# Transformer layers: gated FFNs with stick-breaking, forgetting and memory attention

A Trainium2 kernel in Tile, and a series of changes to it. Each change is traced through the code, then its result is given.

Each layer runs a gated FFN, a mixing block with three attention branches and a second gated FFN, with float32 values split into high and low F32R parts for the PE. PE work is kept as generator jobs in `Q`; `weave` emits job steps, up to a limit, during the waits of a `Sub` chain that does the residual addition and RMS norm per 256-token half. `Norm` sums squares into `acc`, keeps the last slice apart in `last`, and `rstd` overwrites `acc` with the reciprocal root. A deferred `Sub` hands unnormalised `us` to the FFN, which multiplies by `acc` in `hidden`; a non-deferred one multiplies in `normed`. Tile orders accesses by emission order and shares slots by tag: 5 for `f32t`, 6 for `v`, 4 for `u`, 4 PSUM banks each for `mm` and `z`.

## The inputs

The reference program's inputs, by name, type and shape:

~~~text
x: float32 [1, 512, 1024]
mem: float32 [1, 256, 1024]
ffn1_pre_g: float32 [2, 1024]
ffn1_post_g: float32 [2, 1024]
ffn1_w_gate: float32 [2, 1024, 2816]
ffn1_w_up: float32 [2, 1024, 2816]
ffn1_w_down: float32 [2, 2816, 1024]
mix_pre_g: float32 [2, 1024]
mix_post_g: float32 [2, 1024]
w_in: float32 [2, 1024, 3592]
b_forget: float32 [2, 8]
mem_norm_g: float32 [1024]
w_mem_kv: float32 [2, 1024, 1024]
w_gate: float32 [2, 1024, 3072]
b_gate: float32 [2, 3072]
w_br_sb: float32 [2, 512, 1024]
w_br_fox: float32 [2, 512, 1024]
w_br_mem: float32 [2, 512, 1024]
w_out: float32 [2, 1024, 1024]
ffn2_pre_g: float32 [2, 1024]
ffn2_post_g: float32 [2, 1024]
ffn2_w_gate: float32 [2, 1024, 2816]
ffn2_w_up: float32 [2, 1024, 2816]
ffn2_w_down: float32 [2, 2816, 1024]
~~~

## The kernel

This version passes the check below. Parts that the changes do not touch are left out, as marked.

~~~python
import math
from contextlib import ExitStack
import concourse.bass as bass
import concourse.tile as tile
from concourse import mybir
from concourse.masks import make_identity
from concourse._compat import with_exitstack
F32 = mybir.dt.float32
F32R = mybir.dt.float32r
BF16 = mybir.dt.bfloat16
AF = mybir.ActivationFunctionType
ALU = mybir.AluOpType
AX = mybir.AxisListType
PSUM = bass.MemoryType.PSUM
P = 128
EPS = 1e-6
@with_exitstack
def kernel_body(
    ctx: ExitStack,
    tc: tile.TileContext,
    x: bass.AP,
    mem: bass.AP,
# ... lines 23 to 45 left out
):
    nc = tc.nc
    _, S, D = x.shape
    M = mem.shape[1]
    L = w_in.shape[0]
    NT = S // P
    ND = D // P
    MT = M // P
    HD = 64
    NP = 4
    NH = 8
    HEAD_ROWS = ((slice(0, HD), slice(HD, P), 0), (slice(HD, P), slice(0, HD), 1))
    NMH = 4
    FF_CHUNKS = (6, 8, 8)
    TRI = (0, 512, 896, 1152)
    TRIW = 1408
    QLO = (0, 128, 256, 256)
    cst = ctx.enter_context(tc.tile_pool(name="cst", bufs=1))
    sb = ctx.enter_context(tc.tile_pool(name="sb", bufs=1))
    ps = ctx.enter_context(tc.tile_pool(name="ps", bufs=1, space=PSUM))
    nc.scalar.preload_act_table_set("natural_log_exp_and_others")
    ident = cst.tile([P, P], F32, name="ident")
    make_identity(nc, ident)
    ident16 = cst.tile([P, P], BF16, name="ident16")
    mean_w = cst.tile([P, P], F32, name="mean_w")
    nc.vector.memset(mean_w[:], 1.0 / D)
    eps_t = cst.tile([P, 1], F32, name="eps_t")
    nc.vector.memset(eps_t[:], EPS)
    one_t = cst.tile([P, 1], F32, name="one_t")
    nc.vector.memset(one_t[:], 1.0)
    negones = cst.tile([P, P], F32R, name="negones")
    negtri = cst.tile([P, P], F32R, name="negtri")
    causal16 = cst.tile([P, P], BF16, name="causal16")
    strict16 = cst.tile([P, P], BF16, name="strict16")
    sel = cst.tile([104, NH], F32R, name="sel")
    def tmp(name):
        return sb.tile([P, S], F32, tag="f32t", bufs=5, name=name)
    BUFS = {"u": 4, "v": 6, "q": 2, "k": 2, "o": 8, "tri": 2, "raw": 2, "rs": 1, "wh": 4, "wl": 4, "f": 4}
    def stile(shape, tag, name, dt=F32R):
        return sb.tile(shape, dt, tag=tag, bufs=BUFS[tag], name=name)
    def blk(tag, name):
        return stile([P, 2, S], tag, name)
    def pbank(tag, name):
        return ps.tile([P, S], F32, tag=tag, bufs=4, name=name)
    gain_srcs = (ffn1_pre_g, ffn1_post_g, mix_pre_g, mix_post_g, ffn2_pre_g, ffn2_post_g)
    LD = L * ND
    gains = cst.tile([P, 6, L, ND], F32, name="gains")
    memg = cst.tile([P, ND], F32, name="memg")
    nbgate = cst.tile([P, L, 3 * ND], F32, name="nbgate")
    bfor = cst.tile([104, L], F32, name="bfor")
    vec0 = cst.tile([LD, P], F32, name="vec0")
    nc.sync.dma_start(vec0[:], gain_srcs[0].rearrange("l (d p) -> (l d) p", p=P))
    def first_gain():
        pt = pbank("z", "vec0_t")
        nc.tensor.transpose(pt[:, 0:LD], vec0[:], ident[0:LD, 0:LD])
        nc.scalar.copy(gains[:, 0].rearrange("p l d -> p (l d)"), pt[:, 0:LD])
# ... lines 102 to 117 left out
    def more_constants():
        nc.vector.tensor_copy(ident16[:], ident[:])
        t0 = tmp("c0")
        nc.vector.memset(t0[:, :P], -1.0)
        nc.vector.tensor_copy(negones[:], t0[:, :P])
        nc.gpsimd.affine_select(out=t0[:, P:2 * P], in_=t0[:, :P], pattern=[[-1, P]], compare_op=ALU.is_ge,
                                fill=0.0, base=0, channel_multiplier=1)
        nc.vector.tensor_copy(negtri[:], t0[:, P:2 * P])
        nc.vector.memset(t0[:, 2 * P:3 * P], 0.0)
        nc.gpsimd.affine_select(out=t0[:, 3 * P:], in_=t0[:, 2 * P:3 * P], pattern=[[-1, P]], compare_op=ALU.is_ge,
                                fill=-1e30, base=0, channel_multiplier=1)
        nc.vector.tensor_copy(causal16[:], t0[:, 3 * P:])
        nc.gpsimd.affine_select(out=t0[:, 3 * P:], in_=t0[:, 2 * P:3 * P], pattern=[[1, P]], compare_op=ALU.is_gt,
                                fill=-1e30, base=0, channel_multiplier=-1)
        nc.vector.tensor_copy(strict16[:], t0[:, 3 * P:])
        t1 = tmp("c1")
        nc.vector.memset(t1[:104, :8], 0.0)
        for c in (0, 32, 64, 96):
            nc.vector.tensor_scalar(t1[c:c + 8, :8], ident[c:c + 8, c:c + 8], -1.0, None, ALU.mult)
        nc.vector.tensor_copy(sel[:], t1[:104, :8])
        nc.vector.memset(bfor[:], 0.0)
        with nc.allow_non_contiguous_dma(reason="small vectors"):
            for c in (0, 32, 64, 96):
                nc.gpsimd.dma_start(bfor[c:c + 8, :], b_forget.rearrange("l h -> h l"))
    HALVES = (slice(0, S // 2), slice(S // 2, S))
    FULL = slice(0, S)
    def halves_of(c):
        return [h for h in HALVES if c.start <= h.start < c.stop]
    def split(h_ap, l_ap, src, scale=None):
        if scale is None:
            nc.scalar.copy(h_ap, src)
            nc.vector.tensor_tensor(l_ap, src, h_ap.bitcast(F32), ALU.subtract)
        else:
            nc.scalar.activation(h_ap, src, AF.Copy, scale=scale)
            nc.vector.scalar_tensor_tensor(l_ap, src, scale, h_ap.bitcast(F32), ALU.mult, ALU.subtract)
    def log1p_exp(t, z, bias=0.0):
        nc.scalar.activation(t, z, AF.Exp, bias=bias)
        nc.vector.tensor_scalar(t, t, 2.0 ** 62, None, ALU.min)
        nc.scalar.activation(t, t, AF.Ln, bias=one_t[:t.shape[0]])
    def sigmoid_neg(t, z, bias):
        log1p_exp(t, z, bias=bias)
        nc.vector.scalar_tensor_tensor(t, z, bias, t, ALU.add, ALU.max)
        nc.scalar.activation(t, t, AF.Exp, scale=-1.0)
    def mm3(pt, lh, ll, rh, rl, start, stop, free=False):
        nc.tensor.matmul(pt, lh, rh, start=start, stop=False, skip_group_check=free)
        nc.tensor.matmul(pt, lh, rl, start=False, stop=False, skip_group_check=free)
        nc.tensor.matmul(pt, ll, rh, start=False, stop=stop, skip_group_check=free)
# ... lines 165 to 175 left out
    def pair_act(ts):
        return lambda k, c=FULL: (ts[k // 2][:, k % 2, 0, c], ts[k // 2][:, k % 2, 1, c])
    def list_act(ts):
        return lambda k, c=FULL: (ts[k][:, 0, c], ts[k][:, 1, c])
    PE_US = 1 / 2370.0
    class Unit:
        def __init__(self, src, k0, nk, c0, ncol, name, scale=None):
            self.tags = ("wh", "wl")
            self.src, self.k0, self.nk, self.c0, self.ncol, self.name, self.scale = src, k0, nk, c0, ncol, name, scale
            self.h = None
        def load(self):
            if self.h is not None:
                return
            shape = [P, self.nk, self.ncol]
            raw = stile(shape, "raw", "raw_" + self.name, F32)
            nc.sync.dma_start(raw[:], self.src[self.k0 * P:(self.k0 + self.nk) * P, self.c0:self.c0 + self.ncol]
                              .rearrange("(k p) c -> p k c", p=P))
            if isinstance(self.tags, str):
                both = stile([P, 2] + shape[1:], self.tags, "w_" + self.name)
                self.h, self.l = both[:, 0], both[:, 1]
            else:
                self.h = stile(shape, self.tags[0], "wh_" + self.name)[:]
                self.l = stile(shape, self.tags[1], "wl_" + self.name)[:]
            split(self.h, self.l, raw[:], scale=self.scale)
    def wpair(src, ktiles, c0, name, scale=None):
        return [Unit(src, k, min(4, ktiles - k), c0, 256, f"{name}_{k}", scale) for k in range(0, ktiles, 4)]
    class Queue:
        AHEAD = 4
        def __init__(self):
            self.jobs, self.at, self.gen, self.hold = [], 0, None, False
        def add(self, units, run):
            self.jobs.append((units, run))
            return len(self.jobs)
        def step(self, limit):
            while True:
                if self.gen is None:
                    if self.at >= limit:
                        return None
                    for un in self.jobs[self.at][0]:
                        un.load()
                    if not self.hold:
                        self.load_ahead()
                    self.gen = self.jobs[self.at][1]()
                for us_ in self.gen:
                    return us_
                self.gen = None
                self.at += 1
        def load_ahead(self, n=AHEAD):
            ahead, i = 0, self.at + 1
            while i < len(self.jobs) and ahead < n:
                for un in self.jobs[i][0]:
                    un.load()
                    ahead += 1
                i += 1
            self.hold = False
        def until(self, n):
            while self.step(n) is not None:
                pass
        def weave(self, chain, limit, later=None):
            t = 0.0
            for kind, us_ in chain:
                if kind == "pe":
                    t += us_
                    continue
                if kind == "open":
                    limit = later
                    continue
                if kind == "load":
                    self.load_ahead(us_)
                    continue
                ready = t + us_
                while t < ready:
                    dt = self.step(limit)
                    t = ready if dt is None else t + dt
    Q = Queue()
    def newton_rstd(r, nt, ms):
        nc.scalar.activation(r, ms, AF.Ln, bias=eps_t[:])
        nc.scalar.activation(r, r, AF.Exp, scale=-0.5)
        nc.vector.scalar_tensor_tensor(nt, ms, EPS, r, ALU.add, ALU.mult)
        nc.vector.scalar_tensor_tensor(nt, nt, -0.5, r, ALU.mult, ALU.mult)
        nc.vector.scalar_tensor_tensor(r, nt, 1.5, r, ALU.add, ALU.mult)
    class Norm:
        def __init__(self, name, tag=None):
            self.name, self.last = name, {}
            self.acc = stile([P, S], tag, "acc_" + name, F32) if tag else tmp("acc_" + name)
        def square(self, d, src, c):
            if d == 0:
                nc.scalar.square(self.acc[:, c], src)
                return
            sq = tmp(f"sq_{self.name}_{d}_{c.start}")
            nc.scalar.square(sq[:, c], src)
            self.accumulate(d, sq[:, c], c)
        def square2(self, i, src, c):
            n = c.stop - c.start
            sq = tmp(f"sq_{self.name}_{i}_{c.start}")
            s2 = sq[:, :2 * n].rearrange("p (e q) -> p e q", e=2)
            nc.scalar.square(s2, src)
            if i == 0:
                nc.gpsimd.tensor_tensor(self.acc[:, c], s2[:, 0], s2[:, 1], ALU.add)
            else:
                for e in range(2):
                    self.accumulate(2 * i + e, s2[:, e], c)
        def accumulate(self, d, sq, c):
            if d == ND - 1:
                self.last[c.start] = sq
            else:
                nc.gpsimd.tensor_tensor(self.acc[:, c], self.acc[:, c], sq, ALU.add)
        def rstd(self, c):
            pt = pbank("z", f"ms_{self.name}_{c.start}")
            nc.tensor.matmul(pt[:, c], mean_w[:], self.acc[:, c], start=True, stop=False)
            nc.tensor.matmul(pt[:, c], mean_w[:], self.last[c.start], start=False, stop=True)
            r = self.acc[:, c]
            newton_rstd(r, tmp(f"nt_{self.name}_{c.start}")[:, c], pt[:, c])
            return r.unsqueeze(1).broadcast_to([P, 2, c.stop - c.start])
    hT = []
    hsave = nc.dram_tensor("hsave", (ND // 2, P, 2, S), F32, kind="Internal").ap()
    def new_h(name):
        hT[:] = [stile([P, 2, S], "o", f"h{name}_{i}", F32) for i in range(ND // 2)]
    def new_f(name):
        return [stile([P, 2, S], "f", f"{name}_{i}", F32) for i in range(ND // 2)]
    class Sub:
        def __init__(self, name, g_post, g_pre, deferred=False):
            self.name, self.g_post, self.g_pre, self.deferred = name, g_post, g_pre, deferred
            self.us, self.turned = [], {}
        def begin(self):
            self.fs, self.nrm = new_f("f" + self.name), Norm("f" + self.name)
# ... lines 302 to 306 left out
        def alloc(self):
            if not self.us:
                self.nxt = Norm("h" + self.name, "rs" if self.deferred else None)
                self.us = [stile([P, 2, 2, S], "u", f"us_{self.name}_{i}") for i in range(ND // 2)]
        def pre_h(self, i, c):
            for e in range(2):
                nc.scalar.activation(self.us[i][:, e, 0, c], hT[i][:, e, c], AF.Copy,
                                     scale=self.g_pre[:, 2 * i + e:2 * i + e + 1])
        def pre_l(self, i, c):
            for e in range(2):
                nc.vector.scalar_tensor_tensor(self.us[i][:, e, 1, c], hT[i][:, e, c],
                                               self.g_pre[:, 2 * i + e:2 * i + e + 1],
                                               self.us[i][:, e, 0, c].bitcast(F32), ALU.mult, ALU.subtract)
        def residual(self, c):
            r = self.nrm.rstd(c)
            yield ("pe", 0.9)
            yield ("wait", W_R0)
            if not self.deferred and c == HALVES[1]:
                self.nxt.rstd(HALVES[0])
                yield ("pe", 0.9)
            for i in range(ND // 2):
                f, h = self.fs[i][:, :, c], hT[i][:, :, c]
                nc.vector.tensor_tensor(f, f, r, ALU.mult)
                nc.vector.tensor_tensor(h, h, f, ALU.add)
                if self.deferred:
                    self.pre_h(i, c)
                    if i > 0:
                        self.pre_l(i - 1, c)
                        self.nxt.square2(i - 1, hT[i - 1][:, :, c], c)
                else:
                    self.nxt.square2(i, h, c)
                    for e in range(2):
                        nc.scalar.activation(f[:, e], h[:, e], AF.Copy, scale=self.g_pre[:, 2 * i + e:2 * i + e + 1])
                yield ("wait", W_PAIR)
            if self.deferred:
                i = ND // 2 - 1
                self.pre_l(i, c)
                self.nxt.square2(i, hT[i][:, :, c], c)
        def normed(self, c):
            r = self.nxt.acc[:, c].unsqueeze(1).broadcast_to([P, 2, c.stop - c.start])
            for i in range(ND // 2):
                f = self.fs[i][:, :, c]
                nc.vector.tensor_tensor(f, f, r, ALU.mult)
                split(self.us[i][:, :, 0, c], self.us[i][:, :, 1, c], f)
                yield ("wait", W_NPAIR)
        def token_h(self):
            self.hs = [stile([P, D], "v", f"hs{t}", F32) for t in range(NT)]
            for t in range(NT):
                for hf in range(2):
                    self.turn(hT, t, hf)
                    (nc.scalar.copy if hf else nc.vector.tensor_copy)(self.hs[t][:, hf * S:(hf + 1) * S], self.turned.pop((t, hf))[:])
                    yield 0.45
        def turn(self, src, t, hf):
            pt = self.turned[t, hf] = pbank("z", f"tt{t}_{hf}")
            for e in range(4):
                nc.tensor.transpose(pt[:, e * P:(e + 1) * P], src[2 * hf + e // 2][:, e % 2, t * P:(t + 1) * P], ident[:])
        def finish(self, c):
            tiles = range(c.start // P, c.stop // P)
            yield ("wait", W_RSTD)
            if c == HALVES[0]:
                for t in tiles:
                    self.turn(self.fs, t, 0)
            n = len(tiles)
            pt = pbank("z", f"ms_out{c.start}")
            for i, t in enumerate(tiles):
                for k, sq in enumerate((self.nrm.acc[:, c], self.nrm.last[c.start])):
                    nc.tensor.matmul(pt[:, i:i + 1], sq[:, i * P:(i + 1) * P], mean_w[:, 0:1],
                                     start=(i == 0 and k == 0), stop=(i == n - 1 and k == 1))
            st = sb.tile([P, 2 * n], F32, tag="st4", bufs=4, name=f"rst{c.start}")
            r, nt = st[:, :n], st[:, n:]
            newton_rstd(r, nt, pt[:, :n])
            for hf in range(2):
                for t in tiles:
                    if (t, hf) not in self.turned:
                        self.turn(self.fs, t, hf)
            yield ("pe", 1.5)
            for hf in range(2):
                for i, t in enumerate(tiles):
                    o = self.hs[t][:, hf * S:(hf + 1) * S]
                    nc.vector.scalar_tensor_tensor(o, self.turned.pop((t, hf))[:], r[:, i:i + 1], o, ALU.mult, ALU.add)
                    nc.sync.dma_start(out[0, t * P:(t + 1) * P, hf * S:(hf + 1) * S], o)
            if c == HALVES[0]:
                yield ("wait", 5.0)
                for t in range(c.stop // P, NT):
                    self.turn(self.fs, t, 0)
                yield ("pe", 0.9)
        def factors(self):
            yield ("wait", W_DF0)
            self.nxt.rstd(HALVES[0])
            yield ("pe", 0.9)
            yield ("wait", W_DF1)
            self.nxt.rstd(HALVES[1])
            yield ("pe", 0.9)
        def chain(self, c):
            self.alloc()
            Q.hold = True
            yield ("wait", W_RSTD)
            yield from self.residual(c)
            if c == HALVES[0]:
                yield ("load", 4)
            elif self.deferred:
                yield ("open", 0)
                yield from self.factors()
                yield ("load", 2)
            else:
                yield from self.normed(HALVES[0])
                yield ("load", 4)
                yield ("wait", W_RES)
                self.nxt.rstd(HALVES[1])
                yield ("pe", 0.9)
                yield ("wait", W_N0)
                yield from self.normed(HALVES[1])
    W_DF0, W_DF1 = 0.0, 4.0
    W_R0, W_PAIR, W_N0, W_NPAIR = 4.0, 1.6, 1.5, 1.3
    W_RSTD, W_RES = 2.0, 2.0
    def ffn(l, src, wg, wu, wd, dst, name, spare, aside=None):
        hid, st = {}, {}
        tags = ["q"] * 2 + ["k"] * 2 + ["o"] * 4 + ["v"] * 2
        act = lambda k, c=FULL: pair_act(src.us)(k, c)
        def hidden(f, pg, pu):
            s, r = tmp(f"s{name}_{f}"), src.nxt.acc
            nc.vector.tensor_tensor(s[:], pg[:], r[:], ALU.mult)
            nc.scalar.activation(s[:], s[:], AF.Silu)
            nc.vector.tensor_tensor(s[:], pu[:], s[:], ALU.mult)
            nc.gpsimd.tensor_tensor(s[:], s[:], r[:], ALU.mult)
            hid[f] = blk(tags[f % len(tags)], f"hid{name}_{f}")
            split(hid[f][:, 0], hid[f][:, 1], s[:])
            if f == sum(FF_CHUNKS) - 1:
                tc.keep_in_program_order(nc.scalar.preload_act_table_set("natural_log_exp_and_others"))
        def halved(f, ug, uu, half):
            if half == 0:
                st["p"] = [pbank("mm", f"p{x}{name}_{f + m}") for x in "gu" for m in range(2)]
            c = HALVES[half]
            for i, pt in enumerate(st["p"]):
                yield from gemm(pt[:, c], (ug, uu)[i // 2], i % 2, lambda k: act(k, c))
            if half == 1:
                for m in range(2):
                    hidden(f + m, st["p"][m], st["p"][2 + m])
        def gates(f, ug):
            st[f] = [pbank("mm", f"pg{name}_{f + m}") for m in range(2)]
            for m in range(2):
                yield from gemm(st[f][m][:], ug, m, act)
        def ups(f, uu):
            for m in range(2):
                pu = pbank("mm", f"pu{name}_{f + m}")
                yield from gemm(pu[:], uu, m, act)
                hidden(f + m, st[f][m], pu)
        def down_out(ci, d, pt, c):
            if ci == 0 and d == 0:
                dst.begin()
            f = dst.fs[d // 2][:, d % 2, c]
            if ci == 0:
                nc.scalar.copy(f, pt[:, c])
            else:
                nc.vector.tensor_tensor(f, f, pt[:, c], ALU.add)
            if ci == len(FF_CHUNKS) - 1:
                dst.gained(d, c)
        f0, marks = 0, {}
        for ci, nch in enumerate(FF_CHUNKS):
            for f in range(f0, f0 + nch, 2):
                ug = wpair(wg[l], ND, f * P, f"g{name}_{f}")
                uu = wpair(wu[l], ND, f * P, f"u{name}_{f}")
                if f == 0:
                    marks["early"] = ug + uu
                    for un, place in zip(ug + uu, ("tri", "tri", (spare, spare), (spare, spare))):
                        un.tags = place
                    marks["first_a"] = Q.add(ug + uu, lambda ug=ug, uu=uu: halved(0, ug, uu, 0))
                    marks["first_b"] = Q.add([], lambda ug=ug, uu=uu: halved(0, ug, uu, 1))
                else:
                    Q.add(ug, lambda f=f, ug=ug: gates(f, ug))
                    Q.add(uu, lambda f=f, uu=uu: ups(f, uu))
            if ci == 0 and name == "a0":
                Q.add([], vectors)
            if aside is not None and ci == len(FF_CHUNKS) - 1:
                Q.add([], aside)
            hact = lambda k, c=FULL, f0=f0: (hid[f0 + k][:, 0, c], hid[f0 + k][:, 1, c])
            down(wd[l, f0 * P:(f0 + nch) * P], nch, hact, lambda d, pt, c, ci=ci: down_out(ci, d, pt, c),
                 f"d{name}_{ci}", marks if ci == len(FF_CHUNKS) - 1 else None)
            f0 += nch
        return marks
    def down(w, ktiles, act, emit, name, marks=None, slow_k=None):
        st = {}
        def group(dp, un):
            for m in range(2):
# ... lines 491 to 493 left out
                emit(d, pt, FULL)
        def late(uns, half):
            if half == 0:
                st["p"] = [pbank("mm", f"p{name}_{ND // 2 + i}") for i in range(4)]
# ... lines 498 to 516 left out
    mem_rstd = cst.tile([P, MT, 2], F32, name="mem_rstd")
# ... lines 518 to 550 left out
    def mem_kv(l, mn, ks, vs):
        mact = lambda k: (mn[0][:, k], mn[1][:, k])
        def keys(c, un):
            kt = stile([P, 2, 2, M], "v", f"mk{l}_{c}")
            for m in range(2):
                pt = pbank("mm", f"pmk{l}_{c}_{m}")
                yield from gemm(pt[:, :M], un, m, mact)
                split(kt[:, 0, m], kt[:, 1, m], pt[:, :M])
            ks.append(kt)
        def values(c, un):
            vt = stile([P, 2, MT, 256], "v", f"mv{l}_{c}")
            pt = yield from vproj(un, mact, range(MT), f"pmv{l}_{c}")
            split(vt[:, 0].rearrange("p t c -> p (t c)"), vt[:, 1].rearrange("p t c -> p (t c)"), pt[:])
            vs.append(vt)
        for c in range(2):
            un = wpair(w_mem_kv[l], ND, c * 256, f"mk{l}_{c}")
            Q.add(un, lambda c=c, un=un: keys(c, un))
        for c in range(2):
            un = wpair(w_mem_kv[l], ND, 512 + c * 256, f"mv{l}_{c}")
            last = Q.add(un, lambda c=c, un=un: values(c, un))
        return last
# ... lines 572 to 585 left out
    def tri_tile(name):
        t = stile([P, 2, TRIW], "tri", name)
        nc.gpsimd.memset(t[:, :, TRI[3]:TRI[3] + P].bitcast(F32), 0.0)
        return t
    def attend(pv, j, vts, pj, tri, ot, name):
        r, rl, _ = HEAD_ROWS[j]
        for kt in range(NT):
            lo = QLO[kt]
            v = vts[kt // 2][:, 2 * (kt % 2) + pj, 2 * j:2 * j + 2, :].rearrange("p e c -> p (e c)")
            for part in range(2):
                nc.tensor.matmul(pv[:, lo:], v, tri[:, part, TRI[kt]:TRI[kt] + S - lo], start=(kt == 0 and part == 0),
                                 stop=(kt == NT - 1 and part == 1), skip_group_check=True)
        s = tmp("s" + name)
        nc.scalar.copy(s[r], pv[rl])
        nc.vector.tensor_tensor(s[r], pv[r], s[r], ALU.add)
        split(ot[r, 0], ot[r, 1], s[r])
    def stick_head(q, k, vts, pj, j, ot, name):
        r = HEAD_ROWS[j][0]
        sp = tri_tile("sp" + name)
        rs = stile([P, 2, 640], "rs", "rs" + name)
        rest = (slice(0, 384), slice(384, 640))
        pzs, ts, order = {}, {}, (3, 2, 1, 0)
        for kt in order:
            lo, w = QLO[kt], S - kt * P
            pz = pzs[kt] = pbank("z", f"z{name}_{kt}")
            ks = slice(kt * P, (kt + 1) * P)
            nc.tensor.matmul(pz[:, lo:], k[:, j, ks], q[:, j, lo:], start=True, stop=False, skip_group_check=True)
            nc.tensor.matmul(pz[:, lo:], k[r, 2, ks], q[r, j, lo:], start=False, stop=False, skip_group_check=True)
            nc.tensor.matmul(pz[:, ks], ident16[:], strict16[:], start=False, stop=True, skip_group_check=True)
            zr = pz[:, kt * P:]
            t = tmp(f"t{name}_{kt}")
            log1p_exp(t[:, :w], zr)
            nc.vector.tensor_tensor(t[:, :w], zr, t[:, :w], ALU.max)
            a = TRI[kt] + kt * P - lo
            split(sp[:, 0, a:a + w], sp[:, 1, a:a + w], t[:, :w])
            if 0 < kt < NT - 1:
                nc.vector.tensor_tensor(t[:, P:w], t[:, P:w], ts[kt + 1][:, :w - P], ALU.add)
                c = rest[kt - 1]
                split(rs[:, 0, c], rs[:, 1, c], t[:, :w])
            ts[kt] = t
        yield ("pe", 1.5)
        yield ("wait", W_SB0)
        wt = tri_tile("w" + name)
        for kt in order:
            lo, w = QLO[kt], S - kt * P
            pz = pzs[kt]
            for part in range(2):
                if kt < 2:
                    nc.tensor.matmul(pz[:, (kt + 1) * P:], negones[:], rs[:, part, rest[kt]],
                                     start=False, stop=False, skip_group_check=True)
                elif kt == 2:
                    nc.tensor.matmul(pz[:, 2 * P:], negones[:], sp[:, part, TRI[3]:],
                                     start=False, stop=False, skip_group_check=True)
            for part in range(2):
                nc.tensor.matmul(pz[:, lo:], negtri[:], sp[:, part, TRI[kt]:TRI[kt] + S - lo],
                                 start=False, stop=(part == 1), skip_group_check=True)
            t = tmp(f"w{name}_{kt}")
            nc.scalar.activation(t[:, :w], pz[:, kt * P:], AF.Exp)
            a = TRI[kt] + kt * P - lo
            split(wt[:, 0, a:a + w], wt[:, 1, a:a + w], t[:, :w])
        yield ("pe", 2.0)
        yield ("wait", W_SB1)
        attend(pbank("mm", "pv" + name), j, vts, pj, wt, ot, name)
        yield ("pe", 1.2)
    def fox_head(q, k, vts, pj, j, hd, cs, ot, name):
        r = HEAD_ROWS[j][0]
        rc = slice(j * HD, j * HD + 40)
        ptile = []
        for i in range(NT):
            w = (i + 1) * P
            wp = max(w, 256)
            pz = pbank("z", f"z{name}_{i}")
            qs = slice(i * P, (i + 1) * P)
            nc.tensor.matmul(pz[:, :wp], q[:, j, qs], k[:, j, :wp], start=True, stop=False)
            nc.tensor.matmul(pz[:, :wp], q[r, j, qs], k[r, 2, :wp], start=False, stop=False)
            nc.tensor.matmul(pz[:, :wp], sel[rc, hd:hd + 1].broadcast_to([40, P]), cs[rc, :wp], start=False, stop=False)
            nc.tensor.matmul(pz[:, qs], ident16[:], causal16[:], start=False, stop=True)
            st = sb.tile([P, 2], F32, tag="st", bufs=8, name=f"st{name}_{i}")
            nc.vector.tensor_reduce(st[:, 0:1], pz[:, :w], AX.X, ALU.max, negate=True)
            p = tmp(f"p{name}_{i}")
            nc.scalar.activation(p[:, :w], pz[:, :w], AF.Exp, bias=st[:, 0:1], accum_out=st[:, 1:2])
            nc.vector.reciprocal(st[:, 1:2], st[:, 1:2])
            nc.vector.tensor_scalar(p[:, :w], p[:, :w], st[:, 1:2], None, ALU.mult)
            ptile.append(p)
        yield ("pe", 2.6)
        yield ("wait", W_FX0)
        tri = tri_tile("pt" + name)
        for kt in range(NT):
            pt = pbank("z", f"pt{name}_{kt}")
            for i in range(kt, NT):
                nc.tensor.transpose(pt[:, i * P:(i + 1) * P], ptile[i][:, kt * P:(kt + 1) * P], ident[:])
            a = TRI[kt] + kt * P - QLO[kt]
            w = S - kt * P
            split(tri[:, 0, a:a + w], tri[:, 1, a:a + w], pt[:, kt * P:])
        yield ("pe", 1.1)
        yield ("wait", W_FX1)
        attend(pbank("mm", "pv" + name), j, vts, pj, tri, ot, name)
        yield ("pe", 1.2)
    def mem_head(q, ks, vs, hd, ot, name):
        scale = P ** -0.5
        pts = []
        for i2 in range(NT // 2):
            pz = pbank("z", f"z{name}_{i2}")
            for e in range(2):
                i = 2 * i2 + e
                qs = slice(i * P, (i + 1) * P)
                kk = ks[hd // 2]
                mm3(pz[:, e * M:(e + 1) * M], q[:, 0, qs], q[:, 1, qs],
                    kk[:, 0, hd % 2], kk[:, 1, hd % 2], e == 0, e == 1)
            st = sb.tile([P, 4], F32, tag="st4", bufs=4, name=f"st{name}_{i2}")
            p = tmp(f"p{name}_{i2}")
            nc.vector.tensor_reduce(st[:, 0:2], pz[:].rearrange("p (e m) -> p e m", e=2), AX.X, ALU.max, negate=True)
            nc.vector.tensor_scalar(st[:, 0:2], st[:, 0:2], scale, None, ALU.mult)
            for e in range(2):
                c = slice(e * M, (e + 1) * M)
                nc.scalar.activation(p[:, c], pz[:, c], AF.Exp, bias=st[:, e:e + 1], scale=scale,
                                     accum_out=st[:, 2 + e:3 + e])
            nc.vector.reciprocal(st[:, 2:4], st[:, 2:4])
            for e in range(2):
                c = slice(e * M, (e + 1) * M)
                nc.vector.tensor_scalar(p[:, c], p[:, c], st[:, 2 + e:3 + e], None, ALU.mult)
            pts.append(p)
        yield ("pe", 1.3)
        yield ("wait", W_MM0)
        tri = stile([P, 2, TRIW], "tri", "pt" + name)
        for kt in range(MT):
            pt = pbank("z", f"pt{name}_{kt}")
            for i in range(NT):
                a = (i % 2) * M + kt * P
                nc.tensor.transpose(pt[:, i * P:(i + 1) * P], pts[i // 2][:, a:a + P], ident[:])
            c = slice(kt * S, (kt + 1) * S)
            split(tri[:, 0, c], tri[:, 1, c], pt[:])
        yield ("pe", 0.9)
        yield ("wait", W_MM1)
        pv = pbank("mm", "pv" + name)
        for kt in range(MT):
            c = slice(kt * S, (kt + 1) * S)
            vc = slice((hd % 2) * P, (hd % 2 + 1) * P)
            v = vs[hd // 2]
            mm3(pv[:], v[:, 0, kt, vc], v[:, 1, kt, vc], tri[:, 0, c], tri[:, 1, c], kt == 0, kt == MT - 1)
        split(ot[:, 0], ot[:, 1], pv[:])
        yield ("pe", 1.3)
    W_SB0, W_SB1 = 7.0, 7.0
    W_FX0, W_FX1 = 6.0, 5.0
    W_MM0, W_MM1 = 4.0, 3.5
    def forget_cumsum(l, act, holder):
        raw = sb.tile([P, ND, NH], F32, tag="wfr", bufs=1, name=f"wfr{l}")
        with nc.allow_non_contiguous_dma(reason="eight columns"):
            nc.sync.dma_start(raw[:], w_in[l, :, 3072:3080].rearrange("(k p) c -> p k c", p=P))
        wf = [stile([P, ND, 104], "v", f"wf{l}_{i}") for i in range(2)]
        for i in range(2):
            nc.gpsimd.memset(wf[i][:].bitcast(F32), 0.0)
        for c in (0, 32, 64, 96):
            split(wf[0][:, :, c:c + 8], wf[1][:, :, c:c + 8], raw[:])
        pt = pbank("mm", f"pfl{l}")
        for k in range(ND):
            mm3(pt[:104], wf[0][:, k], wf[1][:, k], *act(k), k == 0, k == ND - 1)
            yield 3 * S * PE_US
        a, b = tmp(f"fa{l}"), tmp(f"fb{l}")
        nc.vector.tensor_scalar(b[:104], pt[:104], bfor[:, l:l + 1], -1.0, ALU.add, ALU.mult)
        log1p_exp(a[:104], b[:104])
        nc.vector.tensor_tensor(a[:104], b[:104], a[:104], ALU.max)
        nc.vector.tensor_tensor_scan(b[:104], one_t[:104].broadcast_to([104, S]), a[:104], 0.0, ALU.mult, ALU.subtract)
        cs = sb.tile([104, S], F32R, tag="cs", bufs=1, name=f"cs{l}")
        nc.vector.tensor_copy(cs[:], b[:104])
        for c in (32, 96):
            nc.vector.tensor_tensor(cs[c:c + 8], b[c:c + 8], cs[c:c + 8].bitcast(F32), ALU.subtract)
        holder["cs"] = cs
    def mixing(l, src, ks, vs, dst):
        act = lambda k, c=FULL: pair_act(src.us)(k, c)
        st, marks = {}, {}
        def q_mem(uns, half):
            if half == 0:
                st["p"] = [pbank("mm", f"pqm{l}_{i}") for i in range(NMH)]
# ... lines 760 to 832 left out
        def out_emit(d, pt, c):
# ... lines 834 to 839 left out
            dst.gained(d, c)
        down(w_out[l], ND, lambda k, c=FULL: list_act(st["ms"])(k, c), out_emit, f"wo{l}", marks, slow_k=6)
        def run():
            Q.until(marks["first_b"])
            for i in range(ND // 2):
                nc.sync.dma_start(hsave[i], hT[i][:])
            st["o", 2] = [blk("o", f"om{l}_{i}") for i in range(NMH)]
            def mems():
                gens = [mem_head(st["qm"][i], ks, vs, i, st["o", 2][i], f"m{l}_{i}") for i in range(NMH)]
                def part(g):
                    for kind, us_ in g:
                        yield (kind, us_)
                        if kind == "wait":
                            return
                yield from part(gens[0])
                for i in range(NMH):
                    if i + 1 < NMH:
                        yield from ((k_, u_) for k_, u_ in part(gens[i + 1]) if k_ == "pe")
                    yield from gens[i]
            Q.weave(mems(), marks[0, 0])
            for br in range(2):
                st["o", br] = [blk("o", f"o{l}_{br}_{p}") for p in range(NP)]
                for p in range(NP):
                    Q.until(marks[br, p])
                    q, k = st.pop(("q", br, p)), st.pop(("k", br, p))
                    vt = st["v", br, p // 2]
                    for j in range(2):
                        nm = f"{'sf'[br]}{l}_{p}_{j}"
                        ot = st["o", br][p]
                        if br == 0:
                            head = stick_head(q, k, vt, p % 2, j, ot, nm)
                        else:
                            head = fox_head(q, k, vt, p % 2, j, 2 * p + j, st["cs"], ot, nm)
                        Q.weave(head, marks["m", br, p])
                Q.until(marks["m", br, NP - 1])
        marks["run"] = run
        return marks
    LAYERS = range(L)
    kvs = [([], []) for _ in LAYERS]
    subs = [Sub("x", None, gains[:, 0, 0], True)]
    for l in LAYERS:
        subs.append(Sub(f"a{l}", gains[:, 1, l], gains[:, 2, l]))
        subs.append(Sub(f"b{l}", gains[:, 3, l], gains[:, 4, l], True))
        subs.append(Sub(f"c{l}", gains[:, 5, l], gains[:, 0, l + 1] if l < L - 1 else None, l < L - 1))
    def start(sub, half):
        c = HALVES[half]
        for t in range(2 * half, 2 * half + 2):
            ts_ = slice(t * P, (t + 1) * P)
            for hf in range(2):
                pt = pbank("z", f"xt{t}_{hf}")
                for e in range(4):
                    d = 4 * hf + e
                    nc.tensor.transpose(pt[:, e * P:(e + 1) * P], xraw[t][:, d * P:(d + 1) * P], ident[:])
                for i in range(2):
                    nc.vector.tensor_copy(hT[2 * hf + i][:, :, ts_],
                                          pt[:, i * 256:(i + 1) * 256].rearrange("p (e q) -> p e q", e=2))
            yield ("pe", 0.9)
        if half == 0:
            first_gain()
        for i in range(ND // 2):
            sub.pre_h(i, c)
            sub.pre_l(i, c)
        for i in range(ND // 2):
            sub.nxt.square2(i, hT[i][:, :, c], c)
        if half == 1:
            yield ("open", 0)
            yield from sub.factors()
    def boundary(sub, before, after, later=None, early=()):
        Q.until(before["late_a"] - 1)
        for un in early:
            un.load()
        Q.until(before["late_a"])
        Q.weave(sub.chain(HALVES[0]), before["late_b"])
        Q.until(before["late_b"])
        Q.weave(sub.chain(HALVES[1]), after, later)
    new_h("x")
    subs[0].alloc()
    xraw = [stile([P, D], "v", f"xraw{t}", F32) for t in range(NT)]
    mc = None
    for l in LAYERS:
        i, mn = 3 * l, []
        ma = ffn(l, subs[i], ffn1_w_gate, ffn1_w_up, ffn1_w_down, subs[i + 1], f"a{l}", "v",
                 lambda l=l, mn=mn: mem_norm(l, mn))
        kv_end = mem_kv(l, mn, *kvs[l])
        mb = mixing(l, subs[i + 1], *kvs[l], subs[i + 2])
        if l == 0:
            for half, limit in enumerate((0, ma["first_a"])):
                for t in range(2 * half, 2 * half + 2):
                    nc.sync.dma_start(xraw[t][:], x[0, t * P:(t + 1) * P, :])
                for un in Q.jobs[0][0][2 * half:2 * half + 2]:
                    un.load()
                Q.weave(start(subs[0], half), limit, ma["first_b"])
            more_constants()
        else:
            boundary(subs[i], mc, ma["first_a"], ma["first_b"], ma["early"])
        boundary(subs[i + 1], ma, kv_end)
        mb["run"]()
        mc = ffn(l, subs[i + 2], ffn2_w_gate, ffn2_w_up, ffn2_w_down, subs[i + 3], f"c{l}", "o",
                 subs[i + 3].token_h if l == L - 1 else None)
        boundary(subs[i + 2], mb, mc["first_a"], mc["first_b"], mc["early"])
    Q.until(mc["late_a"])
    Q.weave(subs[-1].finish(HALVES[0]), mc["late_b"])
    Q.until(mc["late_b"])
    for step in subs[-1].finish(HALVES[1]):
        pass
_INS = ['x', 'mem', 'ffn1_pre_g', 'ffn1_post_g', 'ffn1_w_gate', 'ffn1_w_up', 'ffn1_w_down',
        'mix_pre_g', 'mix_post_g', 'w_in', 'b_forget', 'mem_norm_g', 'w_mem_kv', 'w_gate', 'b_gate',
        'w_br_sb', 'w_br_fox', 'w_br_mem', 'w_out',
        'ffn2_pre_g', 'ffn2_post_g', 'ffn2_w_gate', 'ffn2_w_up', 'ffn2_w_down']
def kernel(**inputs):
    import numpy as _np
    import concourse.bacc as _bacc
    from concourse.bass_utils import run_bass_kernel_spmd as _run
    nc = _bacc.Bacc("TRN2", target_bir_lowering=False, num_devices=1)
    arrays, args = {}, []
    for name in _INS:
        a = _np.ascontiguousarray(inputs[name])
        arrays[f"in_{name}_dram"] = a
        args.append(nc.dram_tensor(f"in_{name}_dram", a.shape, mybir.dt.from_np(a.dtype), kind="ExternalInput").ap())
    args.append(nc.dram_tensor("out_0_dram", (1, 512, 1024), F32, kind="ExternalOutput").ap())
# ... lines 960 to 964 left out
~~~

## The check

Each version is built for the chip and then run in the instruction-level simulator with its race detector on. The run must end, and the outputs must be finite and agree with the reference within bounds. A version can fail by a data race (a PSUM bank conflict among them), a semaphore race, a deadlock, NaN or inf, wrong values, a read of memory that it has not written, or a refusal by the build. The simulator fills memory that was never written with NaN and refuses most reads of bytes that still belong to an earlier tile. Tile gives a tile its slot at its first write; tiles of one tag take their slots in the order in which the code first writes them, while other ready work may be reordered; a deadlock over slots is found when the kernel is built.

## Change 1, to the kernel above

~~~diff
--- before.py
+++ after.py
@@ -77,7 +77,7 @@
     negtri = cst.tile([P, P], F32R, name="negtri")
     causal16 = cst.tile([P, P], BF16, name="causal16")
     strict16 = cst.tile([P, P], BF16, name="strict16")
-    sel = cst.tile([104, NH], F32R, name="sel")
+    sel = cst.tile([104, NH], F32, name="sel")
     def tmp(name):
         return sb.tile([P, S], F32, tag="f32t", bufs=5, name=name)
     BUFS = {"u": 4, "v": 6, "q": 2, "k": 2, "o": 8, "tri": 2, "raw": 2, "rs": 1, "wh": 4, "wl": 4, "f": 4}
@@ -237,11 +237,8 @@
                 if kind == "pe":
                     t += us_
                     continue
-                if kind == "open":
-                    limit = later
-                    continue
                 if kind == "load":
-                    self.load_ahead(us_)
+                    self.load_ahead()
                     continue
                 ready = t + us_
                 while t < ready:
@@ -319,11 +316,6 @@
                                                self.us[i][:, e, 0, c].bitcast(F32), ALU.mult, ALU.subtract)
         def residual(self, c):
             r = self.nrm.rstd(c)
-            yield ("pe", 0.9)
-            yield ("wait", W_R0)
-            if not self.deferred and c == HALVES[1]:
-                self.nxt.rstd(HALVES[0])
-                yield ("pe", 0.9)
             for i in range(ND // 2):
                 f, h = self.fs[i][:, :, c], hT[i][:, :, c]
                 nc.vector.tensor_tensor(f, f, r, ALU.mult)
@@ -332,7 +324,6 @@
                     self.pre_h(i, c)
                     if i > 0:
                         self.pre_l(i - 1, c)
-                        self.nxt.square2(i - 1, hT[i - 1][:, :, c], c)
                 else:
                     self.nxt.square2(i, h, c)
                     for e in range(2):
@@ -647,9 +638,17 @@
         yield ("wait", W_SB1)
         attend(pbank("mm", "pv" + name), j, vts, pj, wt, ot, name)
         yield ("pe", 1.2)
-    def fox_head(q, k, vts, pj, j, hd, cs, ot, name):
-        r = HEAD_ROWS[j][0]
-        rc = slice(j * HD, j * HD + 40)
+    def fox_pre(q, k, j, hd, cs, name):
+        r, ro, _ = HEAD_ROWS[j]
+        rs_ = slice(ro.start, min(ro.stop, 104))
+        qk = stile([P, 2, 640], "rs", "qk" + name)
+        nc.gpsimd.tensor_copy(qk[r, 0, :S], q[r, j])
+        nc.gpsimd.tensor_copy(qk[r, 1, :S], k[r, 2])
+        nc.gpsimd.memset(qk[ro, 0, :S].bitcast(F32), 1.0)
+        nc.vector.tensor_scalar(qk[rs_, 1, :S], cs[rs_].bitcast(F32), sel[rs_, hd:hd + 1], None, ALU.mult)
+        return qk
+    def fox_head(q, k, vts, pj, j, qk, ot, name, ahead):
+        rc = slice(0, 104 if j == 0 else P)
         ptile = []
         for i in range(NT):
             w = (i + 1) * P
@@ -657,8 +656,7 @@
             pz = pbank("z", f"z{name}_{i}")
             qs = slice(i * P, (i + 1) * P)
             nc.tensor.matmul(pz[:, :wp], q[:, j, qs], k[:, j, :wp], start=True, stop=False)
-            nc.tensor.matmul(pz[:, :wp], q[r, j, qs], k[r, 2, :wp], start=False, stop=False)
-            nc.tensor.matmul(pz[:, :wp], sel[rc, hd:hd + 1].broadcast_to([40, P]), cs[rc, :wp], start=False, stop=False)
+            nc.tensor.matmul(pz[:, :wp], qk[rc, 0, qs], qk[rc, 1, :wp], start=False, stop=False)
             nc.tensor.matmul(pz[:, qs], ident16[:], causal16[:], start=False, stop=True)
             st = sb.tile([P, 2], F32, tag="st", bufs=8, name=f"st{name}_{i}")
             nc.vector.tensor_reduce(st[:, 0:1], pz[:, :w], AX.X, ALU.max, negate=True)
@@ -667,7 +665,7 @@
             nc.vector.reciprocal(st[:, 1:2], st[:, 1:2])
             nc.vector.tensor_scalar(p[:, :w], p[:, :w], st[:, 1:2], None, ALU.mult)
             ptile.append(p)
-        yield ("pe", 2.6)
+        yield ("pe", 1.5)
         yield ("wait", W_FX0)
         tri = tri_tile("pt" + name)
         for kt in range(NT):
@@ -679,6 +677,7 @@
             split(tri[:, 0, a:a + w], tri[:, 1, a:a + w], pt[:, kt * P:])
         yield ("pe", 1.1)
         yield ("wait", W_FX1)
+        ahead()
         attend(pbank("mm", "pv" + name), j, vts, pj, tri, ot, name)
         yield ("pe", 1.2)
     def mem_head(q, ks, vs, hd, ot, name):
@@ -857,11 +856,12 @@
                         yield from ((k_, u_) for k_, u_ in part(gens[i + 1]) if k_ == "pe")
                     yield from gens[i]
             Q.weave(mems(), marks[0, 0])
+            fx = {}
             for br in range(2):
                 st["o", br] = [blk("o", f"o{l}_{br}_{p}") for p in range(NP)]
                 for p in range(NP):
                     Q.until(marks[br, p])
-                    q, k = st.pop(("q", br, p)), st.pop(("k", br, p))
+                    q, k = st["q", br, p], st["k", br, p]
                     vt = st["v", br, p // 2]
                     for j in range(2):
                         nm = f"{'sf'[br]}{l}_{p}_{j}"
@@ -869,7 +869,13 @@
                         if br == 0:
                             head = stick_head(q, k, vt, p % 2, j, ot, nm)
                         else:
-                            head = fox_head(q, k, vt, p % 2, j, 2 * p + j, st["cs"], ot, nm)
+                            def pre(p, j):
+                                if j == 2:
+                                    p, j = p + 1, 0
+                                if p < NP and (p, j) not in fx and ("k", br, p) in st:
+                                    fx[p, j] = fox_pre(st["q", br, p], st["k", br, p], j, 2 * p + j, st["cs"], f"{l}_{p}_{j}")
+                            pre(p, j)
+                            head = fox_head(q, k, vt, p % 2, j, fx[p, j], ot, nm, lambda p=p, j=j: pre(p, j + 1))
                         Q.weave(head, marks["m", br, p])
                 Q.until(marks["m", br, NP - 1])
         marks["run"] = run
~~~

The change moves the fox bias into `qk` tiles built by `fox_pre`, makes `sel` F32, and removes `weave`'s open step and several waits, `square2` and `rstd` calls from `residual`. Two things are to be checked: whether `nxt.acc` still receives every pair's squares and an `rstd` before its readers, and whether every `qk` row in `rc` is written and the merged matmul equals the two it replaces.

For a non-deferred `Sub`, `square2` leaves the squares of slices 0 to 6 in `acc` and slice 7 in `last`. `chain` still calls `self.nxt.rstd(HALVES[1])`, but the call for `HALVES[0]` stood in `residual` and is gone. `normed(HALVES[0])` therefore multiplies tokens 0 to 255 by a raw sum of seven squares.

`stick_head` takes key blocks 3, 2, 1, 0. Blocks 3 and 2 use only normalised tokens; `kt = 1` is the first whose keys and queries both carry the raw factor. For unit entries that is about 7 times 7 on each score. `log1p_exp` applies `Exp` with no maximum subtracted, and `min` comes later, so scores above 88 give inf. Deferred chains also lose pairs 0 to 2, so `accumulate(6, ...)` reads an unwritten `acc`; the first follows `mb["run"]()`, which holds these heads.

The `qk` tiles hold: rows 0 to 103, or all 128, are written. The bias rows include one high and one low row of `cs` times -1 against ones, the rest times 0, as the replaced matmul had.

Verdict: it produces NaN or inf.

Result: the version produced NaN or inf.

~~~text
NonfiniteError: dt.float32@zs0_0_0_1_4007_set+128:[[512, 128], [1, 384]]_acted has 2528 nonfinite elements, 5.143229166666666%
~~~

## Change 2, to the kernel above

~~~diff
--- before.py
+++ after.py
@@ -231,14 +231,11 @@
         def until(self, n):
             while self.step(n) is not None:
                 pass
-        def weave(self, chain, limit, later=None):
+        def weave(self, chain, limit):
             t = 0.0
             for kind, us_ in chain:
                 if kind == "pe":
                     t += us_
-                    continue
-                if kind == "open":
-                    limit = later
                     continue
                 if kind == "load":
                     self.load_ahead(us_)
@@ -321,9 +318,6 @@
             r = self.nrm.rstd(c)
             yield ("pe", 0.9)
             yield ("wait", W_R0)
-            if not self.deferred and c == HALVES[1]:
-                self.nxt.rstd(HALVES[0])
-                yield ("pe", 0.9)
             for i in range(ND // 2):
                 f, h = self.fs[i][:, :, c], hT[i][:, :, c]
                 nc.vector.tensor_tensor(f, f, r, ALU.mult)
@@ -343,7 +337,9 @@
                 self.pre_l(i, c)
                 self.nxt.square2(i, hT[i][:, :, c], c)
         def normed(self, c):
-            r = self.nxt.acc[:, c].unsqueeze(1).broadcast_to([P, 2, c.stop - c.start])
+            r = self.nxt.rstd(c)
+            yield ("pe", 0.9)
+            yield ("wait", W_N0)
             for i in range(ND // 2):
                 f = self.fs[i][:, :, c]
                 nc.vector.tensor_tensor(f, f, r, ALU.mult)
@@ -402,22 +398,18 @@
             Q.hold = True
             yield ("wait", W_RSTD)
             yield from self.residual(c)
-            if c == HALVES[0]:
-                yield ("load", 4)
-            elif self.deferred:
-                yield ("open", 0)
-                yield from self.factors()
-                yield ("load", 2)
-            else:
-                yield from self.normed(HALVES[0])
-                yield ("load", 4)
-                yield ("wait", W_RES)
-                self.nxt.rstd(HALVES[1])
-                yield ("pe", 0.9)
-                yield ("wait", W_N0)
-                yield from self.normed(HALVES[1])
-    W_DF0, W_DF1 = 0.0, 4.0
-    W_R0, W_PAIR, W_N0, W_NPAIR = 4.0, 1.6, 1.5, 1.3
+            if self.deferred:
+                if c == HALVES[0]:
+                    yield ("wait", W_DF)
+                else:
+                    yield from self.factors()
+                    yield ("load", 2)
+                return
+            yield ("load", 4)
+            yield ("wait", W_RES)
+            yield from self.normed(c)
+    W_DF, W_DF0, W_DF1 = 0.0, 0.0, 4.0
+    W_R0, W_PAIR, W_N0, W_NPAIR = 1.5, 2.2, 1.5, 1.3
     W_RSTD, W_RES = 2.0, 2.0
     def ffn(l, src, wg, wu, wd, dst, name, spare, aside=None):
         hid, st = {}, {}
@@ -468,8 +460,8 @@
                 uu = wpair(wu[l], ND, f * P, f"u{name}_{f}")
                 if f == 0:
                     marks["early"] = ug + uu
-                    for un, place in zip(ug + uu, ("tri", "tri", (spare, spare), (spare, spare))):
-                        un.tags = place
+                    for un, tags in zip(ug + uu, ("tri", "tri", (spare, spare), (spare, spare))):
+                        un.tags = tags
                     marks["first_a"] = Q.add(ug + uu, lambda ug=ug, uu=uu: halved(0, ug, uu, 0))
                     marks["first_b"] = Q.add([], lambda ug=ug, uu=uu: halved(0, ug, uu, 1))
                 else:
@@ -734,7 +726,7 @@
             nc.sync.dma_start(raw[:], w_in[l, :, 3072:3080].rearrange("(k p) c -> p k c", p=P))
         wf = [stile([P, ND, 104], "v", f"wf{l}_{i}") for i in range(2)]
         for i in range(2):
-            nc.gpsimd.memset(wf[i][:].bitcast(F32), 0.0)
+            nc.vector.memset(wf[i][:].bitcast(F32), 0.0)
         for c in (0, 32, 64, 96):
             split(wf[0][:, :, c:c + 8], wf[1][:, :, c:c + 8], raw[:])
         pt = pbank("mm", f"pfl{l}")
@@ -902,16 +894,15 @@
         for i in range(ND // 2):
             sub.nxt.square2(i, hT[i][:, :, c], c)
         if half == 1:
-            yield ("open", 0)
             yield from sub.factors()
-    def boundary(sub, before, after, later=None, early=()):
+    def boundary(sub, before, now, after, early=()):
         Q.until(before["late_a"] - 1)
         for un in early:
             un.load()
         Q.until(before["late_a"])
-        Q.weave(sub.chain(HALVES[0]), before["late_b"])
+        Q.weave(sub.chain(HALVES[0]), now)
         Q.until(before["late_b"])
-        Q.weave(sub.chain(HALVES[1]), after, later)
+        Q.weave(sub.chain(HALVES[1]), after)
     new_h("x")
     subs[0].alloc()
     xraw = [stile([P, D], "v", f"xraw{t}", F32) for t in range(NT)]
@@ -923,20 +914,20 @@
         kv_end = mem_kv(l, mn, *kvs[l])
         mb = mixing(l, subs[i + 1], *kvs[l], subs[i + 2])
         if l == 0:
-            for half, limit in enumerate((0, ma["first_a"])):
+            for half in range(2):
                 for t in range(2 * half, 2 * half + 2):
                     nc.sync.dma_start(xraw[t][:], x[0, t * P:(t + 1) * P, :])
                 for un in Q.jobs[0][0][2 * half:2 * half + 2]:
                     un.load()
-                Q.weave(start(subs[0], half), limit, ma["first_b"])
+                Q.weave(start(subs[0], half), ma["first_b"])
             more_constants()
         else:
-            boundary(subs[i], mc, ma["first_a"], ma["first_b"], ma["early"])
-        boundary(subs[i + 1], ma, kv_end)
+            boundary(subs[i], mc, mc["late_b"], ma["first_b"], ma["early"])
+        boundary(subs[i + 1], ma, kv_end, mb["first_a"])
         mb["run"]()
         mc = ffn(l, subs[i + 2], ffn2_w_gate, ffn2_w_up, ffn2_w_down, subs[i + 3], f"c{l}", "o",
                  subs[i + 3].token_h if l == L - 1 else None)
-        boundary(subs[i + 2], mb, mc["first_a"], mc["first_b"], mc["early"])
+        boundary(subs[i + 2], mb, mb["late_b"], mc["first_b"], mc["early"])
     Q.until(mc["late_a"])
     Q.weave(subs[-1].finish(HALVES[0]), mc["late_b"])
     Q.until(mc["late_b"])
~~~

The change normalises each half of a non-deferred `Sub` in its own chain, drops `weave`'s open step, passes `boundary` a limit for each half, and retunes the waits. Two things are to be checked: whether `halved` reads only written parts of `us` when `chain(HALVES[1])` is woven up to `first_b`, and whether each half of `nxt.acc` gets one `rstd` after its last `square2`.

`weave` keeps one limit, so `chain(HALVES[1])` of a deferred `Sub` may step `halved(0, ug, uu, 1)` while `residual` still writes that half of `us`; its last `pre_l` follows its last wait. That order is not enforced, but such an unwritten read of part of `us` shows only when a built kernel runs. Each half of `nxt.acc` gets one `rstd`, in `normed(c)` after `residual(c)` or in `factors`.

The build is stopped elsewhere. `for un, tags in zip(` rebinds the list `tags` of `ffn`, which `hidden` reads when its job is emitted. For `a0`, `spare` is `"v"`, so `tags` ends as `("v", "v")` and every `hid` tile asks for `v`, which has 6 slots.

Chunk 0 has 6 tiles; chunk 1 has 8. `hid[6]` to `hid[11]` fill the slots and `hid[12]` waits. Outputs 0 to 3 hold the four `mm` banks and need `hid[12]` as k = 6. Outputs 4 to 7 wait for those banks, yet must read `hid[6]` to `hid[11]` before any `v` slot returns. The circle is closed.

Verdict: it deadlocks.

Result: the version deadlocked.

~~~text
DeadlockException: Deadlock detected!
Tile wfr1_14028 (needed by I-14029, InstDMACopy from kernel.py::726) is waiting for a slot of tag 'wfr' of pool 'sb' (bufs=1); all of that tag's slots are held by wfr0_3545.
Tile hida0_12_1563 (needed by I-1564, InstTensorCopy from kernel.py::148) is waiting for a slot of tag 'v' of pool 'sb' (bufs=6); all of that tag's slots are held by hida0_10_1423, hida0_11_1456, hida0_6_1143, hida0_7_1176, hida0_8_1283, hida0_9_1316.
Tile wh_da0_1_3_0_1665 (needed by I-1667, InstTensorCopy from kernel.py::148) is waiting for a slot of tag 'wh' of pool 'sb' (bufs=4); all of that tag's slots are held by wh_da0_1_0_4_1467, wh_da0_1_1_4_1529, wh_da0_1_2_0_1601, wh_da0_1_2_4_1607.
[cut]
~~~

## Change 3, to the kernel above

~~~diff
--- before.py
+++ after.py
@@ -343,7 +343,9 @@
                 self.pre_l(i, c)
                 self.nxt.square2(i, hT[i][:, :, c], c)
         def normed(self, c):
-            r = self.nxt.acc[:, c].unsqueeze(1).broadcast_to([P, 2, c.stop - c.start])
+            r = self.nxt.rstd(c)
+            yield ("pe", 0.9)
+            yield ("wait", W_N0)
             for i in range(ND // 2):
                 f = self.fs[i][:, :, c]
                 nc.vector.tensor_tensor(f, f, r, ALU.mult)
@@ -402,22 +404,18 @@
             Q.hold = True
             yield ("wait", W_RSTD)
             yield from self.residual(c)
-            if c == HALVES[0]:
-                yield ("load", 4)
-            elif self.deferred:
-                yield ("open", 0)
-                yield from self.factors()
-                yield ("load", 2)
-            else:
-                yield from self.normed(HALVES[0])
-                yield ("load", 4)
-                yield ("wait", W_RES)
-                self.nxt.rstd(HALVES[1])
-                yield ("pe", 0.9)
-                yield ("wait", W_N0)
-                yield from self.normed(HALVES[1])
-    W_DF0, W_DF1 = 0.0, 4.0
-    W_R0, W_PAIR, W_N0, W_NPAIR = 4.0, 1.6, 1.5, 1.3
+            if self.deferred:
+                if c == HALVES[0]:
+                    yield ("wait", W_DF)
+                else:
+                    yield from self.factors()
+                    yield ("load", 2)
+                return
+            yield ("load", 4)
+            yield ("wait", W_RES)
+            yield from self.normed(c)
+    W_DF, W_DF0, W_DF1 = 0.0, 0.0, 4.0
+    W_R0, W_PAIR, W_N0, W_NPAIR = 1.5, 2.2, 1.5, 1.3
     W_RSTD, W_RES = 2.0, 2.0
     def ffn(l, src, wg, wu, wd, dst, name, spare, aside=None):
         hid, st = {}, {}
~~~

The change has `normed` call `rstd`, normalises each half of a non-deferred `Sub` in its own `chain`, drops the open step of `chain`, and retunes the waits. Two things are to be checked: whether nothing needs `nxt.acc` for `HALVES[0]` after the `rstd` that `residual` runs in the second half, and whether `normed(HALVES[0])` in the first chain finds its `fs` half complete and the `us` slots free.

`normed(HALVES[0])` now runs in the first chain: its own `rstd` converts `acc`, and the four `fs` pairs are multiplied and split into `us`. `residual(HALVES[1])` then repeats `self.nxt.rstd(HALVES[0])`, rewriting columns 0 to 255 with a positive, finite number. The `sq` tile kept in `last` stays allocated until that call, as before, and Tile holds that write behind the earlier multiplies. `normed(HALVES[1])` reads the other columns after one `rstd`, and `act` in `mixing` reads `src.us`, where the factor is already applied. `hidden` reads `src.nxt.acc` for `subs[i]` and `subs[i + 2]`, both deferred, whose halves `factors` converts once each.

`residual(HALVES[0])` writes `f` for all four pairs and all eight squares before `normed` starts. The woven late job adds into `fs` columns of `HALVES[1]` only. The four `u` slots belong to the previous `us`, read by `halved`, `gates` and `ups`; `Q.until(before["late_a"])` has emitted all of those, so the slots come free.

With no open step, a deferred second chain stops at `first_a`, and `halved` for half 1 is emitted after `factors`. The new wait constants change interleaving within these limits.

Verdict: it passes the check.

Result: the version passed the check.

## Change 4, to the kernel above

~~~diff
--- before.py
+++ after.py
@@ -337,13 +337,12 @@
                     self.nxt.square2(i, h, c)
                     for e in range(2):
                         nc.scalar.activation(f[:, e], h[:, e], AF.Copy, scale=self.g_pre[:, 2 * i + e:2 * i + e + 1])
-                yield ("wait", W_PAIR)
             if self.deferred:
-                i = ND // 2 - 1
-                self.pre_l(i, c)
-                self.nxt.square2(i, hT[i][:, :, c], c)
+                self.pre_l(ND // 2 - 1, c)
+                for i in range(ND // 2):
+                    self.nxt.square2(i, hT[i][:, :, c], c)
         def normed(self, c):
-            r = self.nxt.acc[:, c].unsqueeze(1).broadcast_to([P, 2, c.stop - c.start])
+            r = self.nxt.rstd(c)
             for i in range(ND // 2):
                 f = self.fs[i][:, :, c]
                 nc.vector.tensor_tensor(f, f, r, ALU.mult)
~~~

The change removes the per-pair wait in `residual`, runs `square2` over all pairs after the loop for a deferred `Sub`, and has `normed` call `nxt.rstd(c)`. Two things are to be checked: whether `nxt.acc` counts each pair's squares once given the `square2` call kept inside the loop, and whether each half of `nxt.acc` passes through `rstd` exactly once before `normed` multiplies by it.

In a deferred `residual`, the loop calls `square2` for pairs 0, 1 and 2, and the new code calls it again for pairs 0 to 3. `square2` with `i == 0` stores `s2[:, 0]` plus `s2[:, 1]` into `acc`, so the first partial sum is overwritten. Slices 2 to 6 are then added once and slice 7 becomes `last`. The sum is right; the removed wait only moves queue steps.

For a non-deferred `Sub`, `residual(HALVES[1])` still calls `self.nxt.rstd(HALVES[0])`, and `chain` still calls `self.nxt.rstd(HALVES[1])`. `normed` now calls `rstd` on each half again. `rstd` works in place, so the second call finds the factor r in `acc`, with `last` unchanged.

In that call the matmul over `acc` weights 128 equal rows by 1/1024, giving r/8, and the matmul over `last` adds slice 7's share, about m/8 for a mean square m. The factor becomes 1/sqrt(r/8 + m/8) where 1/sqrt(m) is due: about 2 in place of 1 for m = 1. In the stick-breaking and forgetting branches queries and keys both take it, so those scores are about four times too large. Everything stays finite, and the attention weights are wrong.

Verdict: it gives wrong values.

Result: the version gave wrong values.

~~~text
output 0 (1, 512, 1024): relative error 5.308e-01 (under 2e-2 is asked for); farthest at (0, 264, 781): 3.591027021408081 for -2.212118625640869
~~~
